# A change to a kernel

A Trainium2 kernel in Tile. Each change is traced through the code before it is run; then its result is given, and at the end why.

## The inputs

From the reference program:

~~~python
D_MODEL = 2048
BATCH = 1
SEQ = 256
DEPTH = 1
SSM_WIDTH = D_MODEL // 2
SSM_GROUP = 16
SSM_GROUPS = SSM_WIDTH // SSM_GROUP
SSM_STATE = 64
ATTN_WIDTH = D_MODEL - SSM_WIDTH
HEAD_DIM = 128
N_HEADS = ATTN_WIDTH // HEAD_DIM
DILATED_BRANCHES = ((128, 1), (512, 4), (2048, 16))
FFN_HIDDEN = ((8 * D_MODEL + 3 * 256 - 1) // (3 * 256)) * 256
IN_PROJ_WIDTH = SSM_WIDTH + 3 * ATTN_WIDTH
N_MOD = 6
DT_MIN = 1e-3
DT_MAX = 1e-1
NORM_EPS = 1e-6
MASK_VALUE = -1e30
kernel_name = "hybrid_s5_dilated_alibi_block"
_drawn_inputs = setup_inputs
def setup_inputs(seed: int = 0) -> dict:
    key = jax.random.key(seed)
    ks = jax.random.split(key, 24)
    f32 = jnp.float32
    nrm = lambda k, shape, s: jax.random.normal(k, shape, f32) * s
    D, G, N, C = D_MODEL, SSM_GROUPS, SSM_STATE, SSM_GROUP
    x = jax.random.normal(ks[0], (BATCH, SEQ, D), f32)
    c = jax.random.normal(ks[1], (BATCH, D), f32)
    w_ada = nrm(ks[2], (DEPTH, D, N_MOD * D), 0.5 * D ** -0.5)
    b_ada = nrm(ks[3], (DEPTH, N_MOD * D), 0.05)
    norm1_w = 1.0 + nrm(ks[4], (DEPTH, D), 0.02)
    w_in = nrm(ks[5], (DEPTH, D, IN_PROJ_WIDTH), D ** -0.5)
    ssm_a_re = -0.5 + nrm(ks[6], (DEPTH, G, N), 0.01)
    ssm_a_im = jnp.pi * jnp.arange(N, dtype=f32)[None, None, :] + nrm(ks[7], (DEPTH, G, N), 0.01)
    ssm_log_dt = jax.random.uniform(ks[8], (DEPTH, G), f32, math.log(DT_MIN), math.log(DT_MAX))
    ssm_b_re = nrm(ks[9], (DEPTH, G, N, C), (2 * C) ** -0.5)
    ssm_b_im = nrm(ks[10], (DEPTH, G, N, C), (2 * C) ** -0.5)
    ssm_c_re = nrm(ks[11], (DEPTH, G, C, N), (2 * N) ** -0.5)
    ssm_c_im = nrm(ks[12], (DEPTH, G, C, N), (2 * N) ** -0.5)
    ssm_d = nrm(ks[13], (DEPTH, G, C), 1.0)
    ssm_w_glu = nrm(ks[14], (DEPTH, SSM_WIDTH, SSM_WIDTH), SSM_WIDTH ** -0.5)
    q_norm_w = 1.0 + nrm(ks[15], (DEPTH, HEAD_DIM), 0.02)
    k_norm_w = 1.0 + nrm(ks[16], (DEPTH, HEAD_DIM), 0.02)
    w_out = nrm(ks[17], (DEPTH, D, D), D ** -0.5)
    norm2_w = 1.0 + nrm(ks[18], (DEPTH, D), 0.02)
    w_ffn_gate = nrm(ks[19], (DEPTH, D, FFN_HIDDEN), D ** -0.5)
    w_ffn_up = nrm(ks[20], (DEPTH, D, FFN_HIDDEN), D ** -0.5)
    w_ffn_down = nrm(ks[21], (DEPTH, FFN_HIDDEN, D), FFN_HIDDEN ** -0.5)
    return {"x": x, "c": c, "w_ada": w_ada, "b_ada": b_ada, "norm1_w": norm1_w,
            "w_in": w_in, "ssm_a_re": ssm_a_re, "ssm_a_im": ssm_a_im,
            "ssm_log_dt": ssm_log_dt, "ssm_b_re": ssm_b_re, "ssm_b_im": ssm_b_im,
            "ssm_c_re": ssm_c_re, "ssm_c_im": ssm_c_im, "ssm_d": ssm_d,
            "ssm_w_glu": ssm_w_glu, "q_norm_w": q_norm_w, "k_norm_w": k_norm_w,
            "w_out": w_out, "norm2_w": norm2_w, "w_ffn_gate": w_ffn_gate,
            "w_ffn_up": w_ffn_up, "w_ffn_down": w_ffn_down}
def setup_inputs(seed=0):
    import zlib
    import numpy as np
    out = dict(_drawn_inputs(seed))
    spreads = {}
    factors = {'norm1_w': 8.0,
     'ssm_a_re': 64.0,
     'ssm_a_im': 64.0,
     'ssm_log_dt': 64.0,
     'ssm_b_re': 64.0,
     'ssm_b_im': 64.0,
     'ssm_c_re': 64.0,
     'ssm_c_im': 64.0,
     'q_norm_w': 8.0,
     'k_norm_w': 8.0,
     'norm2_w': 8.0}
    for name, (base, spread) in spreads.items():
        noise = np.random.default_rng([zlib.crc32(name.encode()), seed]).standard_normal(out[name].shape)
        drawn = base * np.exp(spread * noise) if base else spread * noise
        out[name] = __import__('jax').numpy.asarray(drawn.astype(out[name].dtype))
    for name, factor in factors.items():
        out[name] = (out[name] * factor).astype(out[name].dtype)
    return out
~~~

## The kernel

This version passes the check below. Parts that the changes do not touch are left out, as marked.

~~~python
import math
from contextlib import ExitStack
import concourse.bass as bass
import concourse.tile as tile
from concourse import mybir
F32 = mybir.dt.float32
F32R = mybir.dt.float32r
I32 = mybir.dt.int32
AF = mybir.ActivationFunctionType
ALU = mybir.AluOpType
AX = mybir.AxisListType
PSUM = bass.MemoryType.PSUM
D = 2048
# ... lines 14 to 19 stand in the diff
               ("wq", 1), ("wk", 1), ("are", 32), ("aim", 32), ("ldt", 32), ("d", 32), ("id", 128)):
    COLS[_n] = (_w, _w + _k)
    _w += _k
NSM = _w
def body(tc, sm, tabs, bc, brow, x, wada, wg2, win, wglu, wout, wgate, wup, wdown, out):
    nc = tc.nc
    V, A, PE, G, SP = nc.vector, nc.scalar, nc.tensor, nc.gpsimd, nc.sync
    es = ExitStack()
    pool = lambda name, bufs=1, **k: es.enter_context(tc.tile_pool(name=name, bufs=bufs, **k))
    const = pool("const")
    ring = pool("ring")
    act = pool("act")
    xp = pool("xp")
    acc_p = pool("accp", space=PSUM)
    ms_p = pool("msp", space=PSUM)
# ... lines 35 to 41 stand in the diff
    ident = col("id")
    ones = const.tile([128, 128], F32, name="ones")
    V.memset(ones, 1.0)
    def rsqrt(pool_, v, n, tag):
        y = pool_.tile([128, n], F32, name="rsy" + tag)
        t = pool_.tile([128, n], F32, name="rst" + tag)
        V.tensor_scalar(out=y.bitcast(I32), in0=v.bitcast(I32), scalar1=1, scalar2=None, op0=ALU.arith_shift_right)
        V.tensor_scalar(out=y.bitcast(I32), in0=y.bitcast(I32), scalar1=-1, scalar2=0x5F3759DF, op0=ALU.mult, op1=ALU.add)
        for _ in range(4):
            V.tensor_tensor(out=t, in0=y, in1=y, op=ALU.mult)
            V.tensor_tensor(out=t, in0=t, in1=v, op=ALU.mult)
# ... lines 53 to 66 stand in the diff
    def mm_tok(ps, lhs, hl, j, first, last):
        hi, lo = hl
        for t in range(2):
            for n, (a, w) in enumerate(((0, hi), (0, lo), (1, hi))):
                PE.matmul(ps[:, t], lhsT=lhs(a, t), rhs=w[:, j], start=first and n == 0, stop=last and n == 2)
    s1 = ExitStack()
# ... lines 73 to 82 stand in the diff
    V.tensor_scalar(out=sc_t, in0=sc_t, scalar1=0.5, scalar2=0.5, op0=ALU.mult, op1=ALU.add)
    V.tensor_tensor(out=cs, in0=sc_t, in1=col("c"), op=ALU.mult)
# ... lines 85 to 119 stand in the diff
                PE.matmul(ps[32 * q:32 * q + 32], lhsT=c32[:, kc], rhs=wt[:, j], start=kc < 4, stop=kc >= 12)
            if h < 7:
                yield
        kind, b = divmod(blk, 4)
        ev = T2([128, 512], "adaev")
        A.copy(ev, ps)
        cols = slice(b * 4, b * 4 + 4)
# ... lines 127 to 133 stand in the diff
        else:
            pc = ms([128, 4], "adac")
            for j in range(4):
                PE.matmul(pc[:, j:j + 1], lhsT=ev[:, j * 128:(j + 1) * 128], rhs=ones[:, 0:1], start=True, stop=True)
            if kind in (0, 3):
                n, bn = ("sh1", "bsh1") if kind == 0 else ("sh2", "bsh2")
                V.tensor_tensor(out=gcol[n][:, cols], in0=pc, in1=col(bn)[:, cols], op=ALU.add)
            else:
                n, bn, wn = ("g1", "bsc1", "w1") if kind == 1 else ("g2", "bsc2", "w2")
                V.tensor_tensor(out=gcol[n][:, cols], in0=pc, in1=col(bn)[:, cols], op=ALU.add)
                V.scalar_tensor_tensor(out=gcol[n][:, cols], in0=gcol[n][:, cols], scalar=1.0, in1=col(wn)[:, cols],
                                       op0=ALU.add, op1=ALU.mult)
        yield
# ... lines 147 to 154 stand in the diff
        V.tensor_tensor(out=o, in0=a, in1=b, op=op)
    def ts(o, a, s1_, s2_, o0, o1=None):
        if o1 is None:
            V.tensor_scalar(out=o, in0=a, scalar1=s1_, scalar2=None, op0=o0)
        else:
            V.tensor_scalar(out=o, in0=a, scalar1=s1_, scalar2=s2_, op0=o0, op1=o1)
    dt_ = SC("dt"); ard = SC("ard"); th = SC("th"); tmpa = SC("ta"); tmpb = SC("tb"); tmpc = SC("tc"); tmpd = SC("td")
# ... lines 162 to 247 stand in the diff
                pb = pw[:, 1:4, r, pr].rearrange("p k q -> p q k").unsqueeze(3).to_broadcast([128, 4, 3, 16])
                tt(dst[:, e], pb, Bb, ALU.mult)
# ... lines 250 to 274 stand in the diff
                pb = pw[:, 1:5, r, pr].rearrange("p k q -> p q k").unsqueeze(3).to_broadcast([128, 4, 4, 16])
                tt(dst[:, e], pb, Cb, ALU.mult)
# ... lines 277 to 282 stand in the diff
        for Q in range(4):
            V.scalar_tensor_tensor(out=T[96:128, Q, 3], in0=ident[96:128, 96:128], scalar=col("d")[96:128, 4 * m + Q:4 * m + Q + 1],
                                   in1=pk[96:128, Q], op0=ALU.mult, op1=ALU.add)
        for i in range(3):
# ... lines 287 to 300 stand in the diff
                f = el[:, l, r, pr].unsqueeze(1).unsqueeze(3).to_broadcast([128, 2, 4, n])
                tt(dst[:, :, :, 0:n], E[:, :, :, 0:n], f, ALU.mult)
            tt(E[:, 0, :, n:2 * n], ea[:, 0, :, 0:n], eb[:, 1, :, 0:n], ALU.subtract)
# ... lines 304 to 313 stand in the diff
            ts(tmp[:, k], xnT[kc // 8][:, kc % 8], gcol["g1"][:, kc:kc + 1], gcol["sh1"][:, kc:kc + 1], ALU.mult, ALU.add)
# ... lines 315 to 323 stand in the diff
                        w = slice(c * 128, c * 128 + 128)
# ... lines 325 to 333 stand in the diff
            for i in range(4):
                src = uacc[b][32 * Q:32 * Q + 32].rearrange("p m (j i) -> p m i j", i=4)[:, :, i]
                (A.copy if (Q * 4 + i) % 2 else V.tensor_copy)(U[32 * i:32 * i + 32, 4 * b:4 * b + 4, Q], src)
    yT = [P8([128, 4, 2, 256], f"yT{i}", F32R) for i in range(2)]
    def ssm_batch(m):
        wv, te = wv_t[m], te_t[m]
        Vt = wv[:, 1]
        T = te[:, 0:512].rearrange("p (q r c) -> p q r c", q=4, r=4)
        E = te[:, 512:1024].rearrange("p (e q j) -> p e q j", e=2, q=4)
        S = ms([128, 2, 4, 64], "S")
# ... lines 344 to 371 stand in the diff
            for r in range(4):
                PE.matmul(yq[:, r], lhsT=T[:, Q, r], rhs=U[:, m, Q], start=r == 0, stop=False, skip_group_check=True,
                          tile_position=(0, 32 * Q))
            for r in range(4):
# ... lines 376 to 388 stand in the diff
        A.mul(dst[:, 0], yf, 0.5)
        V.scalar_tensor_tensor(out=dst[:, 1], in0=yf, scalar=0.5, in1=dst[:, 0].bitcast(F32), op0=ALU.mult, op1=ALU.subtract)
    dct = p1.tile([128, 2, 384], F32, name="dct")
# ... lines 392 to 398 stand in the diff
        psv = ps.rearrange("p t (h e) -> p t h e", h=4)
        A.activation(sq, psv, AF.Square)
        ssq = p2.tile([128, 8], F32, name="ssq", bufs=2)
# ... lines 402 to 410 stand in the diff
            tp = ms([128, 2, 256], "qtp")
            for h2 in range(2):
                for t in range(2):
# ... lines 414 to 489 stand in the diff
                    w = slice(c * 128, c * 128 + 128)
                    for n, (wt, a) in enumerate(((hl[0], 0), (hl[0], 1), (hl[1], 0))):
                        PE.matmul(z[:, c], lhsT=wt[:, j, w], rhs=yT[kc // 4][:, kc % 4, a], start=(kc == 0 and n == 0 and c % 2 == 0),
                                  stop=(kc == 7 and n == 2), skip_group_check=True)
            step()
        th_ = T4([128, 4, 256], "zth")
        A.activation(th_, z, AF.Tanh, scale=0.5)
        yy = T4([128, 4, 256], "zy")
        tt(yy, yT[nb][:, :, 0].bitcast(F32), yT[nb][:, :, 1].bitcast(F32), ALU.add)
        V.scalar_tensor_tensor(out=yy, in0=th_, scalar=1.0, in1=yy, op0=ALU.add, op1=ALU.mult)
        mt = act.tile([128, 4, 2, 256], F32R, name="mixS", tag="act", bufs=4)
        A.mul(mt[:, :, 0], yy, 0.5)
        V.scalar_tensor_tensor(out=mt[:, :, 1], in0=yy, scalar=0.5, in1=mt[:, :, 0].bitcast(F32), op0=ALU.mult, op1=ALU.subtract)
        mix.append(mt)
    x1 = [xp.tile([128, D], F32, name=f"x1{t}", tag="x", bufs=2) for t in range(2)]
# ... lines 505 to 511 stand in the diff
                mm_tok(ps, lambda a, t: src[:, kc % 4, a, t * 128:(t + 1) * 128], hl, j, kc == 0, kc == 15)
            step()
    def wout_post(ps, nb):
        ns = slice(nb * 512, nb * 512 + 512)
        for t in range(2):
            tmp = T2([128, 512], "xg")
            tt(tmp, ps[:, t], gate1["t"][:, ns], ALU.mult)
            tt(x1[t][:, ns], tmp, x1[t][:, ns], ALU.add)
            j2 = T2([128, 512], "xsq")
            A.activation(j2, x1[t][:, ns], AF.Square, accum_out=ss2[:, t, nb:nb + 1])
    ps0 = acc([128, 2, 512], "wo")
# ... lines 523 to 530 stand in the diff
    wout_part(ps0, 0, range(4, 6))
    wout_part(ps1, 1, range(4, 6))
    wout_part(ps0, 0, range(6, 8))
    wout_post(ps0, 0)
    wout_part(ps1, 1, range(6, 8))
    wout_post(ps1, 1)
    for _ in ada:
        pass
    for nb in (2, 3):
        ps = acc([128, 2, 512], "wo")
        wout_part(ps, nb, range(8))
        wout_post(ps, nb)
    sst = const.tile([128, 2], F32, name="sst")
    V.tensor_reduce(out=sst, in_=ss2, axis=AX.X, op=ALU.add)
# ... lines 545 to 547 left out
    for kg in range(4):
        xn = T4([128, 2, 512], "xn2")
# ... lines 550 to 552 left out
        for k2 in range(2):
            tp = ms([128, 2, 256], "xtp")
            for k in range(2):
                for t in range(2):
                    PE.transpose(tp[:, k, t * 128:(t + 1) * 128], xn[:, t, (k2 * 2 + k) * 128:(k2 * 2 + k + 1) * 128], ident)
            for k in range(2):
                kl = k2 * 2 + k
                kc = kg * 4 + kl
                f = T2([128, 256], "h2f")
                ts(f, tp[:, k], gcol["g2"][:, kc:kc + 1], gcol["sh2"][:, kc:kc + 1], ALU.mult, ALU.add)
                A.copy(h[:, kl, 0], f)
                tt(h[:, kl, 1], f, h[:, kl, 0].bitcast(F32), ALU.subtract)
        h2T.append(h)
    s1.close()
    s2 = ExitStack()
    f1 = s2.enter_context(tc.tile_pool(name="f1", bufs=1, reuse_waits="tile"))
# ... lines 569 to 582 stand in the diff
        for j in range(4):
            pb = ms([128, 512], "g2b")
            PE.matmul(pb, lhsT=ones, rhs=gate2[:, j * 512:(j + 1) * 512], start=True, stop=True)
            A.copy(gate2[:, j * 512:(j + 1) * 512], pb)
    for nb in range(NB_F):
        pss = []
# ... lines 589 to 595 stand in the diff
                if hf % 4 == 3 and nb >= 1:
# ... lines 597 to 606 stand in the diff
                for t in range(2):
                    PE.transpose(tp[:, k, t * 128:(t + 1) * 128], sg[:, t, (k2 * 2 + k) * 128:(k2 * 2 + k + 1) * 128], ident)
            split(at[:, 2 * k2:2 * k2 + 2], tp)
        aT.append(at)
    while g2q:
        g2step()
    g2fin()
    for nb in range(4):
# ... lines 615 to 626 stand in the diff
    s2.close()
    es.close()
def layout(inputs):
    import numpy as np
    f = lambda n: np.ascontiguousarray(inputs[n]).astype(np.float32, copy=False)
    ca = np.ascontiguousarray
    def tiles(w):
        K, N = w.shape
        return ca(w.reshape(K // 256, 2, 128, N // 512, 512).transpose(3, 0, 2, 1, 4).reshape(N // 512, K // 256, 128, 1024))
    colv = lambda v: v.reshape(-1, 128).T
    wada, bada = f("w_ada")[0], f("b_ada")[0].reshape(6, D)
    pairs = lambda a: a.reshape(32, 2, 64).transpose(1, 2, 0).reshape(128, 32)
    parts = {"c": colv(f("c")[0]), "w1": colv(f("norm1_w")[0]), "w2": colv(f("norm2_w")[0]),
# ... lines 640 to 650 left out
    bc = np.concatenate([bl(f("ssm_b_re")[0]), bl(f("ssm_b_im")[0]), cl(f("ssm_c_re")[0]), cl(f("ssm_c_im")[0])], 1)
    d = np.arange(256)[:, None] - np.arange(256)[None, :]
    mult = ((d >= 0) & (d <= 128)).astype(np.float32) + ((d >= 0) & (d % 4 == 0)) + ((d >= 0) & (d % 16 == 0))
    dist = np.where(mult > 0, -d, -1e36).astype(np.float32)
    mult = mult.astype(np.float32)
# ... lines 656 to 658 left out
    wg2 = ca(wada[:, 5 * D:].reshape(16, 128, 2, 1024).transpose(2, 0, 1, 3))
    return {"sm": sm, "tabs": ca(tabs), "bc": ca(bc), "brow": ca(bada[[2, 5]]), "x": f("x")[0].reshape(2, 128, D),
            "wada": wa, "wg2": wg2, "win": tiles(f("w_in")[0]), "wglu": tiles(f("ssm_w_glu")[0]), "wout": tiles(f("w_out")[0]),
            "wgate": tiles(f("w_ffn_gate")[0]), "wup": tiles(f("w_ffn_up")[0]), "wdown": tiles(f("w_ffn_down")[0])}
# ... lines 663 to 676 left out
~~~

## The check

Each version is built for the chip and then run in the instruction-level simulator with its race detector on. The run must end, and the outputs must be finite and agree with the reference within bounds. A version can fail by a data race, a semaphore race, a deadlock, NaN or inf, wrong values, a read of memory that it has not written, or a refusal by the build. The simulator fills memory that was never written with NaN and refuses most reads of bytes that still belong to an earlier tile. Tile gives a tile its slot at its first write; tiles of one tag take their slots in the order in which the code first writes them, while other ready work may be reordered; a deadlock over slots is found when the kernel is built.

## Change 1, to the kernel above

~~~diff
--- before.py
+++ after.py
@@ -14,6 +14,8 @@
 HID = 5632
 NB_F = HID // 512
 EPS = 1e-6
+LA = 3
+NTAB = 6
 COLS = {}
 _w = 0
 for _n, _k in (("c", 16), ("w1", 16), ("w2", 16), ("bsh1", 16), ("bsc1", 16), ("bsh2", 16), ("bsc2", 16),
@@ -35,7 +37,7 @@
     def acc(shape, name="acc"):
         return acc_p.tile(shape, F32, name=name, tag="acc", bufs=2)
     def ms(shape, name="ms"):
-        return ms_p.tile(shape, F32, name=name, tag="ms", bufs=4)
+        return ms_p.tile(shape, F32, name=name, tag="ms", bufs=3)
     smt = const.tile([128, NSM], F32, name="smt")
     A.dma_start(smt, sm)
     col = lambda n: smt[:, COLS[n][0]:COLS[n][1]]
@@ -53,14 +55,32 @@
             V.tensor_scalar(out=t, in0=t, scalar1=-0.5, scalar2=1.5, op0=ALU.mult, op1=ALU.add)
             V.tensor_tensor(out=y, in0=y, in1=t, op=ALU.mult)
         return y
-    def wsplit(src):
-        raw = ring.tile([128, 2, 512], F32, name="raw", bufs=4)
+    es.enter_context(tc.manual_schedule(engines={mybir.EngineType.SP}))
+    def load(src):
+        raw = ring.tile([128, 2, 512], F32, name="raw", bufs=6)
         SP.dma_start(raw.rearrange("p k n -> p (k n)"), src)
-        hi = ring.tile([128, 2, 512], F32R, name="whi", bufs=3)
-        lo = ring.tile([128, 2, 512], F32R, name="wlo", bufs=3)
-        A.copy(hi, raw)
-        V.tensor_tensor(out=lo, in0=raw, in1=hi.bitcast(F32), op=ALU.subtract)
-        return hi, lo
+        return raw
+    order = [win[b, kg * 2 + hf] for kg in range(4) for hf in range(2) for b in range(2)]
+    for b in range(2):
+        order += [win[blk, hf] for blk in (2 + b, 4 + b, 6 + b) for hf in range(8)]
+    order += [wglu[nb, hf] for nb in range(2) for hf in range(4)]
+    order += [wout[nb, hf] for nb, hfs in ((0, range(4)), (1, range(4)), (0, range(4, 6)), (1, range(4, 6)),
+                                           (0, range(6, 8)), (1, range(6, 8)), (2, range(8)), (3, range(8))) for hf in hfs]
+    order += [w[nb, hf] for nb in range(NB_F) for w in (wgate, wup) for hf in range(8)]
+    order += [wdown[nb, hf] for nb in range(4) for hf in range(22)]
+    order.reverse()
+    ready = []
+    def ahead(n):
+        while len(ready) < n and order:
+            raw = load(order.pop())
+            hi = ring.tile([128, 2, 512], F32R, name="whi", bufs=4)
+            lo = ring.tile([128, 2, 512], F32R, name="wlo", bufs=4)
+            A.copy(hi, raw)
+            V.tensor_tensor(out=lo, in0=raw, in1=hi.bitcast(F32), op=ALU.subtract)
+            ready.append((hi, lo))
+    def take():
+        ahead(LA)
+        return ready.pop(0)
     def split(dst, src):
         A.copy(dst[:, :, 0], src)
         V.tensor_tensor(out=dst[:, :, 1], in0=src, in1=dst[:, :, 0].bitcast(F32), op=ALU.subtract)
@@ -73,10 +93,18 @@
     sp1 = lambda name, bufs=1, **k: s1.enter_context(tc.tile_pool(name=name, bufs=bufs, **k))
     p1 = sp1("p1")
     p2 = sp1("p2")
-    P8 = lambda shape, name, dt=F32: p2.tile(shape, dt, name=name, tag="s8", bufs=7)
+    P8 = lambda shape, name, dt=F32: p2.tile(shape, dt, name=name, tag="s8", bufs=6)
     P4 = lambda shape, name, dt=F32: p2.tile(shape, dt, name=name, tag="s4", bufs=4)
     T4 = lambda shape, name: p2.tile(shape, F32, name=name, tag="t4", bufs=2)
-    T2 = lambda shape, name: p2.tile(shape, F32, name=name, tag="t2", bufs=5)
+    T2 = lambda shape, name: p2.tile(shape, F32, name=name, tag="t2", bufs=2)
+    def WK(name):
+        w = p2.tile([128, 3, 512], F32, name=name, tag="wk", bufs=2)
+        def part(i, *shape):
+            n = math.prod(shape)
+            names = "abcd"[:len(shape)]
+            v = w[:, i, 0:n]
+            return v.rearrange(f"p ({' '.join(names)}) -> p {' '.join(names)}", **dict(zip(names, shape)))
+        return part
     sc_t = p1.tile([128, 16], F32, name="sct")
     cs = const.tile([128, 16], F32, name="cs")
     A.activation(sc_t, col("c"), AF.Tanh, scale=0.5)
@@ -85,35 +113,12 @@
     c32 = p1.tile([128, 16, 32], F32, name="c32")
     V.memset(c32, 0.0)
     V.tensor_copy(c32[:, :, 0], cs)
-    xt = [xp.tile([128, D], F32, name=f"x{t}", tag="x", bufs=2) for t in range(2)]
-    for t in range(2):
-        A.dma_start(xt[t], x[t])
-    ss1 = p1.tile([128, 2], F32, name="ss1")
-    for t in range(2):
-        junk = P8([128, D], "junk")
-        A.activation(junk, xt[t], AF.Square, accum_out=ss1[:, t:t + 1])
-    V.tensor_scalar(out=ss1, in0=ss1, scalar1=1.0 / D, scalar2=EPS, op0=ALU.mult, op1=ALU.add)
-    rs1 = rsqrt(p1, ss1, 2, "a")
-    V.tensor_scalar(out=xt[0], in0=xt[0], scalar1=rs1[:, 0:1], scalar2=None, op0=ALU.mult)
-    A.mul(xt[1], xt[1], rs1[:, 1:2])
-    xnT = []
-    for h in range(2):
-        xn = P8([128, 8, 256], f"xnT{h}")
-        for q in range(4):
-            ps = ms([128, 2, 256], "tp")
-            for k in range(2):
-                kc = h * 8 + q * 2 + k
-                for t in range(2):
-                    PE.transpose(ps[:, k, t * 128:(t + 1) * 128], xt[t][:, kc * 128:(kc + 1) * 128], ident)
-            (A.copy if q % 2 else V.tensor_copy)(xn[:, 2 * q:2 * q + 2], ps)
-        xnT.append(xn)
     gcol = {n: const.tile([128, 16], F32, name=n) for n in ("g1", "sh1", "g2", "sh2")}
     gate1 = {}
     def ada_block(blk):
-        ps = ms([128, 512], "ada")
+        ps = ms_p.tile([128, 512], F32, name="ada", bufs=1)
         for h in range(8):
-            wt = p2.tile([128, 2, 512], F32, name="adaw", bufs=2)
-            SP.dma_start(wt.rearrange("p k n -> p (k n)"), wada[blk, h])
+            wt = load(wada[blk, h])
             for j in range(2):
                 kc = h * 2 + j
                 q = kc % 4
@@ -127,7 +132,7 @@
         if kind == 2:
             if b == 0:
                 gate1["t"] = P8([128, D], "gate1")
-            SP.dma_start(ev[1:2], brow[0:1, b * 512:(b + 1) * 512])
+            G.dma_start(ev[1:2], brow[0:1, b * 512:(b + 1) * 512])
             pb = ms([128, 512], "adab")
             PE.matmul(pb, lhsT=ones, rhs=ev, start=True, stop=True)
             A.copy(gate1["t"][:, b * 512:(b + 1) * 512], pb)
@@ -147,8 +152,30 @@
     def ada_stream(blks):
         for b in blks:
             yield from ada_block(b)
-    bct = P8([128, 4, 32, 16], "bct")
-    G.dma_start(bct.rearrange("p a b c -> p (a b c)"), bc)
+    ada = ada_stream([8, 9, 10, 11, 12, 13, 14, 15, 16, 17, 18, 19])
+    xt = [xp.tile([128, D], F32, name=f"x{t}", tag="x", bufs=2) for t in range(2)]
+    for t in range(2):
+        A.dma_start(xt[t], x[t])
+    xnT = []
+    def x_norm():
+        ss1 = p1.tile([128, 2], F32, name="ss1")
+        for t in range(2):
+            junk = P8([128, D], "junk")
+            A.activation(junk, xt[t], AF.Square, accum_out=ss1[:, t:t + 1])
+        V.tensor_scalar(out=ss1, in0=ss1, scalar1=1.0 / D, scalar2=EPS, op0=ALU.mult, op1=ALU.add)
+        rs1 = rsqrt(p1, ss1, 2, "a")
+        V.tensor_scalar(out=xt[0], in0=xt[0], scalar1=rs1[:, 0:1], scalar2=None, op0=ALU.mult)
+        A.mul(xt[1], xt[1], rs1[:, 1:2])
+        for h in range(2):
+            xn = P8([128, 8, 256], f"xnT{h}")
+            for q in range(4):
+                ps = ms([128, 2, 256], "tp")
+                for k in range(2):
+                    kc = h * 8 + q * 2 + k
+                    for t in range(2):
+                        PE.transpose(ps[:, k, t * 128:(t + 1) * 128], xt[t][:, kc * 128:(kc + 1) * 128], ident)
+                (A.copy if q % 2 else V.tensor_copy)(xn[:, 2 * q:2 * q + 2], ps)
+            xnT.append(xn)
     def SC(n, w=32):
         return p1.tile([128, w], F32, name="ss_" + n)
     def tt(o, a, b, op):
@@ -162,86 +189,119 @@
     pw = p1.tile([128, 5, 3, 32], F32, name="pw")
     rho4 = SC("rho4")
     el = p1.tile([128, 6, 2, 32], F32, name="el")
-    A.activation(dt_, col("ldt"), AF.Exp)
-    tt(ard, col("are"), dt_, ALU.mult)
-    tt(th, col("aim"), dt_, ALU.mult)
-    A.activation(tmpa, ard, AF.Exp)
-    A.activation(rho4, ard, AF.Exp, scale=4.0)
-    MAGIC = 12582912.0
-    C1 = 6.28125
-    C2 = 0.001934051513671875
-    C3 = 2 * math.pi - C1 - C2
-    ts(tmpb, th, 1.0 / (2 * math.pi), MAGIC, ALU.mult, ALU.add)
-    ts(tmpb, tmpb, MAGIC, None, ALU.subtract)
-    for cst in (C1, C2, C3):
-        V.scalar_tensor_tensor(out=th, in0=tmpb, scalar=-cst, in1=th, op0=ALU.mult, op1=ALU.add)
-    ts(th, th, 3.1415925, -3.1415925, ALU.min, ALU.max)
-    A.activation(tmpb, th, AF.Sin)
-    A.activation(tmpc, th, AF.Sin, scale=0.5)
-    tt(tmpc, tmpc, tmpc, ALU.mult)
-    ts(tmpc, tmpc, -2.0, 1.0, ALU.mult, ALU.add)
-    V.memset(pw[:, 0, 0], 1.0)
-    V.memset(pw[:, 0, 1], 0.0)
-    tt(pw[:, 1, 0], tmpa, tmpc, ALU.mult)
-    tt(pw[:, 1, 1], tmpa, tmpb, ALU.mult)
-    def csq(ore, oim, re, im):
-        tt(tmpd, re, im, ALU.mult)
-        tt(dt_, im, im, ALU.mult)
-        tt(ard, re, re, ALU.mult)
-        tt(ore, ard, dt_, ALU.subtract)
-        ts(oim, tmpd, 2.0, None, ALU.mult)
-    csq(pw[:, 2, 0], pw[:, 2, 1], pw[:, 1, 0], pw[:, 1, 1])
-    tt(tmpd, pw[:, 2, 0], pw[:, 1, 0], ALU.mult)
-    tt(dt_, pw[:, 2, 1], pw[:, 1, 1], ALU.mult)
-    tt(pw[:, 3, 0], tmpd, dt_, ALU.subtract)
-    tt(tmpd, pw[:, 2, 0], pw[:, 1, 1], ALU.mult)
-    tt(dt_, pw[:, 2, 1], pw[:, 1, 0], ALU.mult)
-    tt(pw[:, 3, 1], tmpd, dt_, ALU.add)
-    csq(pw[:, 4, 0], pw[:, 4, 1], pw[:, 2, 0], pw[:, 2, 1])
-    ts(pw[:, :, 2], pw[:, :, 1], -1.0, None, ALU.mult)
-    ts(bct[:, 3], bct[:, 3], -1.0, None, ALU.mult)
-    csq(th, tmpa, tmpc, tmpb)
-    csq(el[:, 0, 0], el[:, 0, 1], th, tmpa)
-    for l in range(5):
-        csq(el[:, l + 1, 0], el[:, l + 1, 1], el[:, l, 0], el[:, l, 1])
-    zr = SC("zr"); zi = SC("zi")
-    tt(tmpa, col("are"), col("are"), ALU.mult)
-    tt(tmpb, col("aim"), col("aim"), ALU.mult)
-    tt(tmpa, tmpa, tmpb, ALU.add)
-    V.reciprocal(tmpa, tmpa)
-    ts(tmpb, pw[:, 1, 0], -1.0, None, ALU.add)
-    tt(zr, tmpb, col("are"), ALU.mult)
-    tt(tmpc, pw[:, 1, 1], col("aim"), ALU.mult)
-    tt(zr, zr, tmpc, ALU.add)
-    tt(zr, zr, tmpa, ALU.mult)
-    tt(zi, pw[:, 1, 1], col("are"), ALU.mult)
-    tt(tmpc, tmpb, col("aim"), ALU.mult)
-    tt(zi, zi, tmpc, ALU.subtract)
-    tt(zi, zi, tmpa, ALU.mult)
-    b16 = lambda a: a.unsqueeze(2).to_broadcast([128, 32, 16])
-    bb0 = T4([128, 2, 32, 16], "bb0")
-    bb1 = T4([128, 2, 32, 16], "bb1")
-    for e in range(2):
-        tt(bb0[:, e], bct[:, e], b16(zr), ALU.mult)
-        tt(bb1[:, e], bct[:, e], b16(zi), ALU.mult)
-    tt(bct[:, 0], bb0[:, 0], bb1[:, 1], ALU.subtract)
-    tt(bct[:, 1], bb0[:, 1], bb1[:, 0], ALU.add)
+    bct = P8([128, 4, 32, 16], "bct")
+    def s5_consts():
+        SP.dma_start(bct.rearrange("p a b c -> p (a b c)"), bc)
+        MAGIC = 12582912.0
+        stt = lambda o, a_, sc, b_, o0, o1: V.scalar_tensor_tensor(out=o, in0=a_, scalar=sc, in1=b_, op0=o0, op1=o1)
+        def horner(o, x, cs_):
+            ts(o, x, cs_[-1], None, ALU.mult)
+            for c_ in cs_[-2:0:-1]:
+                stt(o, o, c_, x, ALU.add, ALU.mult)
+            ts(o, o, cs_[0], None, ALU.add)
+        fact = math.factorial
+        ki = p1.tile([128, 32], I32, name="ki")
+        def vexp(o, x, kf, r):
+            ts(r, x, -87.3, 88.7, ALU.max, ALU.min)
+            ts(kf, r, 1.0 / math.log(2.0), MAGIC, ALU.mult, ALU.add)
+            ts(kf, kf, MAGIC, None, ALU.subtract)
+            for cst in (0.693359375, math.log(2.0) - 0.693359375):
+                stt(r, kf, -cst, r, ALU.mult, ALU.add)
+            ts(ki, kf, 127.0, 8388608.0, ALU.add, ALU.mult)
+            horner(o, r, [1.0 / fact(n) for n in range(9)])
+            tt(o, o, ki.bitcast(F32), ALU.mult)
+            stt(o, x, -87.3, o, ALU.is_ge, ALU.mult)
+        vexp(dt_, col("ldt"), tmpa, tmpb)
+        tt(ard, col("are"), dt_, ALU.mult)
+        tt(th, col("aim"), dt_, ALU.mult)
+        vexp(tmpa, ard, tmpb, tmpc)
+        tt(rho4, tmpa, tmpa, ALU.mult)
+        tt(rho4, rho4, rho4, ALU.mult)
+        C1 = 6.28125
+        C2 = 0.001934051513671875
+        C3 = 2 * math.pi - C1 - C2
+        ts(tmpb, th, 1.0 / (2 * math.pi), MAGIC, ALU.mult, ALU.add)
+        ts(tmpb, tmpb, MAGIC, None, ALU.subtract)
+        for cst in (C1, C2, C3):
+            stt(th, tmpb, -cst, th, ALU.mult, ALU.add)
+        ts(th, th, 0.5, None, ALU.mult)
+        tt(tmpc, th, th, ALU.mult)
+        horner(tmpb, tmpc, [(-1.0) ** n / fact(2 * n + 1) for n in range(8)])
+        tt(tmpb, tmpb, th, ALU.mult)
+        horner(tmpd, tmpc, [(-1.0) ** n / fact(2 * n) for n in range(9)])
+        tt(tmpc, tmpb, tmpb, ALU.mult)
+        tt(tmpb, tmpb, tmpd, ALU.mult)
+        ts(tmpb, tmpb, 2.0, None, ALU.mult)
+        ts(tmpc, tmpc, -2.0, 1.0, ALU.mult, ALU.add)
+        V.memset(pw[:, 0, 0], 1.0)
+        V.memset(pw[:, 0, 1], 0.0)
+        tt(pw[:, 1, 0], tmpa, tmpc, ALU.mult)
+        tt(pw[:, 1, 1], tmpa, tmpb, ALU.mult)
+        def csq(ore, oim, re, im):
+            tt(tmpd, re, im, ALU.mult)
+            tt(dt_, im, im, ALU.mult)
+            tt(ard, re, re, ALU.mult)
+            tt(ore, ard, dt_, ALU.subtract)
+            ts(oim, tmpd, 2.0, None, ALU.mult)
+        csq(pw[:, 2, 0], pw[:, 2, 1], pw[:, 1, 0], pw[:, 1, 1])
+        tt(tmpd, pw[:, 2, 0], pw[:, 1, 0], ALU.mult)
+        tt(dt_, pw[:, 2, 1], pw[:, 1, 1], ALU.mult)
+        tt(pw[:, 3, 0], tmpd, dt_, ALU.subtract)
+        tt(tmpd, pw[:, 2, 0], pw[:, 1, 1], ALU.mult)
+        tt(dt_, pw[:, 2, 1], pw[:, 1, 0], ALU.mult)
+        tt(pw[:, 3, 1], tmpd, dt_, ALU.add)
+        csq(pw[:, 4, 0], pw[:, 4, 1], pw[:, 2, 0], pw[:, 2, 1])
+        ts(pw[:, :, 2], pw[:, :, 1], -1.0, None, ALU.mult)
+        ts(bct[:, 3], bct[:, 3], -1.0, None, ALU.mult)
+        csq(th, tmpa, tmpc, tmpb)
+        csq(el[:, 0, 0], el[:, 0, 1], th, tmpa)
+        for l in range(5):
+            csq(el[:, l + 1, 0], el[:, l + 1, 1], el[:, l, 0], el[:, l, 1])
+        zr = SC("zr"); zi = SC("zi")
+        tt(tmpa, col("are"), col("are"), ALU.mult)
+        tt(tmpb, col("aim"), col("aim"), ALU.mult)
+        tt(tmpa, tmpa, tmpb, ALU.add)
+        V.reciprocal(tmpa, tmpa)
+        ts(tmpb, pw[:, 1, 0], -1.0, None, ALU.add)
+        tt(zr, tmpb, col("are"), ALU.mult)
+        tt(tmpc, pw[:, 1, 1], col("aim"), ALU.mult)
+        tt(zr, zr, tmpc, ALU.add)
+        tt(zr, zr, tmpa, ALU.mult)
+        tt(zi, pw[:, 1, 1], col("are"), ALU.mult)
+        tt(tmpc, tmpb, col("aim"), ALU.mult)
+        tt(zi, zi, tmpc, ALU.subtract)
+        tt(zi, zi, tmpa, ALU.mult)
+        b16 = lambda a: a.unsqueeze(2).to_broadcast([128, 32, 16])
+        bb0 = T4([128, 2, 32, 16], "bb0")
+        bb1 = T4([128, 2, 32, 16], "bb1")
+        for e in range(2):
+            tt(bb0[:, e], bct[:, e], b16(zr), ALU.mult)
+            tt(bb1[:, e], bct[:, e], b16(zi), ALU.mult)
+        tt(bct[:, 0], bb0[:, 0], bb1[:, 1], ALU.subtract)
+        tt(bct[:, 1], bb0[:, 1], bb1[:, 0], ALU.add)
     HV = ((slice(0, 64), slice(0, 16)), (slice(64, 128), slice(16, 32)))
     wv_t, te_t = {}, {}
+    te_x = {}
+    def te_for(m):
+        if m not in (4, 5):
+            return P4([128, 1024], "te")
+        if m == 4:
+            te_x[0] = xp.tile([128, 2, 1024], F32, name="te45", tag="x", bufs=2)
+        return te_x[0][:, m - 4]
     def ssm_tables(m):
         pr = slice(4 * m, 4 * m + 4)
         Bm = bct[:, 0:2, pr]
         Cm = bct[:, 2:4, pr]
         wv = P8([128, 2, 4, 2, 4, 32], f"wv")
-        te = P4([128, 1280], "te")
+        te = te_for(m)
         wv_t[m], te_t[m] = wv, te
         wst = T4([128, 4, 2, 4, 32], "wst")
         G.memset(wst, 0.0)
         for e in range(2):
             for ps_, cs_ in HV:
                 V.tensor_copy(wst[ps_, :, e, 3, cs_], Bm[ps_, e])
-        ta = T2([128, 2, 4, 3, 16], "wta")
-        tb = T2([128, 2, 4, 3, 16], "wtb")
+        wk = WK("wkt")
+        ta, tb = wk(0, 2, 4, 3, 16), wk(1, 2, 4, 3, 16)
         for e in range(2):
             Bb = Bm[:, e].unsqueeze(2).to_broadcast([128, 4, 3, 16])
             for dst, r in ((ta, 0), (tb, 1)):
@@ -250,25 +310,26 @@
         for ps_, cs_ in HV:
             tt(wst[ps_, :, 0, 0:3, cs_], ta[ps_, 0, :, ::-1], tb[ps_, 1, :, ::-1], ALU.subtract)
             tt(wst[ps_, :, 1, 0:3, cs_], ta[ps_, 1, :, ::-1], tb[ps_, 0, :, ::-1], ALU.add)
+        yield
         for h in range(2):
             ps = ms([128, 4, 128], "wtp")
             for q2 in range(2):
                 for e in range(2):
                     PE.transpose(ps[:, q2 * 2 + e], wst[:, h * 2 + q2, e].rearrange("p i c -> p (i c)"), ident)
             A.copy(wv[:, 0, 2 * h:2 * h + 2].rearrange("p q e i c -> p (q e) (i c)"), ps)
-        c0 = T2([128, 4, 2, 32], "c0")
+        c0 = wk(2, 4, 2, 32)
         G.memset(c0, 0.0)
         for ps_, cs_ in HV:
             for e in range(2):
                 V.tensor_copy(c0[ps_, :, e, cs_], Cm[ps_, e])
+        yield
         pk = ms([128, 4, 32], "pk")
         for Q in range(4):
             for e in range(2):
                 PE.matmul(pk[:, Q], lhsT=wst[:, Q, e].rearrange("p i c -> p (i c)"), rhs=c0[:, Q, e], start=e == 0, stop=e == 1)
         Vt = wv[:, 1]
         G.memset(Vt, 0.0)
-        va = T2([128, 2, 4, 4, 16], "va")
-        vb = T2([128, 2, 4, 4, 16], "vb")
+        va, vb = wk(0, 2, 4, 4, 16), wk(1, 2, 4, 4, 16)
         for e in range(2):
             Cb = Cm[:, e].unsqueeze(2).to_broadcast([128, 4, 4, 16])
             for dst, r in ((va, 0), (vb, 2)):
@@ -277,6 +338,7 @@
         for ps_, cs_ in HV:
             tt(Vt[ps_, :, 0, :, cs_], va[ps_, 0], vb[ps_, 1], ALU.subtract)
             tt(Vt[ps_, :, 1, :, cs_], va[ps_, 1], vb[ps_, 0], ALU.add)
+        yield
         T = te[:, 0:512].rearrange("p (q r c) -> p q r c", q=4, r=4)
         G.memset(T[:, :, 0:3], 0.0)
         V.tensor_copy(T[:, :, 3], pk)
@@ -287,14 +349,11 @@
             V.tensor_copy(T[32 * i:32 * i + 32, :, 2], T[32 * i + 32:32 * i + 64, :, 3])
         V.tensor_copy(T[0:64, :, 1], T[64:128, :, 3])
         V.tensor_copy(T[0:32, :, 0], T[96:128, :, 3])
-        dec = te[:, 1024:1280].rearrange("p (q j) -> p q j", q=4)
-        G.tensor_copy(dec, rho4[:, pr].unsqueeze(2).to_broadcast([128, 4, 64]))
-        G.memset(dec[:, :, 0:1], 0.0)
+        yield
         E = te[:, 512:1024].rearrange("p (e q j) -> p e q j", e=2, q=4)
         V.memset(E[:, 0, :, 0:1], 1.0)
         V.memset(E[:, 1, :, 0:1], 0.0)
-        ea = T2([128, 2, 4, 32], "ea")
-        eb = T2([128, 2, 4, 32], "eb")
+        ea, eb = wk(0, 2, 4, 32), wk(1, 2, 4, 32)
         for l in range(6):
             n = 1 << l
             for dst, r in ((ea, 0), (eb, 1)):
@@ -304,10 +363,7 @@
             tt(E[:, 1, :, n:2 * n], ea[:, 1, :, 0:n], eb[:, 0, :, 0:n], ALU.add)
     uacc = [acc([128, 4, 256], f"uacc{i}") for i in range(2)]
     hT = []
-    tabs_done = 0
-    for kg in range(4):
-        for _ in ada_stream([kg, 4 + kg]):
-            pass
+    def make_h(kg):
         tmp = T4([128, 4, 256], "htmp")
         for k in range(4):
             kc = kg * 4 + k
@@ -315,9 +371,11 @@
         h = act.tile([128, 4, 2, 256], F32R, name="hT", tag="act", bufs=4)
         split(h, tmp)
         hT.append(h)
+    def u_units(kg):
+        h = hT[kg]
         for hf in range(2):
             for b in range(2):
-                hl = wsplit(win[b, kg * 2 + hf])
+                hl = take()
                 for j in range(2):
                     k = hf * 2 + j
                     for c in range(4):
@@ -325,9 +383,25 @@
                         for n, (wt, a) in enumerate(((hl[0], 0), (hl[0], 1), (hl[1], 0))):
                             PE.matmul(uacc[b][:, c], lhsT=wt[:, j, w], rhs=h[:, k, a], start=(kg == 0 and k == 0 and n == 0 and c % 2 == 0),
                                       stop=(kg == 3 and k == 3 and n == 2), skip_group_check=True)
-        if kg >= 1:
-            ssm_tables(tabs_done)
-            tabs_done += 1
+                        if c % 2:
+                            yield
+    def tabs_early():
+        for m in range(NTAB):
+            yield from ssm_tables(m)
+    tab_gen = tabs_early()
+    for _ in ada_stream([0, 4]):
+        pass
+    x_norm()
+    s5_consts()
+    for kg in range(4):
+        make_h(kg)
+        ahead(4)
+        a_ = ada_stream([kg + 1, kg + 5]) if kg < 3 else ada
+        u_ = u_units(kg)
+        for n, _ in enumerate(u_):
+            next(a_, None)
+            if kg >= 1 or n >= 8:
+                next(tab_gen, None)
     U = xp.tile([128, 8, 4, 64], F32, name="U", tag="x", bufs=2)
     for b in range(2):
         for Q in range(4):
@@ -344,28 +418,29 @@
         for Q in range(4):
             for e in range(2):
                 PE.matmul(S[:, e, Q], lhsT=wv[:, 0, Q, e].rearrange("p i c -> p (i c)"), rhs=U[:, m, Q], start=True, stop=True)
+        yield
         Er = E[:, 0].unsqueeze(1).to_broadcast([128, 2, 4, 64])
         Ei = E[:, 1].unsqueeze(1).to_broadcast([128, 2, 4, 64])
-        a = T2([128, 2, 4, 64], "ra")
-        b = T2([128, 2, 4, 64], "rb")
+        wk = WK("wks")
+        a, b, s = (wk(i, 2, 4, 64) for i in range(3))
         tt(a, S, Er, ALU.mult)
         tt(b, S, Ei, ALU.mult)
-        s = T2([128, 2, 4, 64], "rs")
         tt(s[:, 0], a[:, 0], b[:, 1], ALU.add)
         tt(s[:, 1], a[:, 1], b[:, 0], ALU.subtract)
-        g = T2([128, 2, 4, 64], "rg")
-        fl = lambda z: z.rearrange("p q j -> p (q j)")
+        yield
+        g, a2, b2 = a, b, s
         for e in range(2):
-            V.tensor_tensor_scan(out=fl(g[:, e]), data0=te[:, 1024:1280], data1=fl(s[:, e]), initial=0.0,
-                                 op0=ALU.mult, op1=ALU.add)
-        a2 = T2([128, 2, 4, 64], "ra2")
-        b2 = T2([128, 2, 4, 64], "rb2")
+            for Q in range(4):
+                V.tensor_tensor_scan(out=g[:, e, Q], data0=rho4[:, 4 * m + Q:4 * m + Q + 1].to_broadcast([128, 64]), data1=s[:, e, Q],
+                                     initial=0.0, op0=ALU.mult, op1=ALU.add)
         tt(a2, g, Er, ALU.mult)
         tt(b2, g, Ei, ALU.mult)
-        hp = T2([128, 2, 4, 64], "hp")
+        hp = g
         V.memset(hp[:, :, :, 0:1], 0.0)
         tt(hp[:, 0, :, 1:64], a2[:, 0, :, 0:63], b2[:, 1, :, 0:63], ALU.subtract)
         tt(hp[:, 1, :, 1:64], a2[:, 1, :, 0:63], b2[:, 0, :, 0:63], ALU.add)
+        yield
+        yield
         y = ms([128, 4, 64], "y")
         for Q in range(4):
             yq = y[32 * Q:32 * Q + 32]
@@ -376,13 +451,15 @@
                 for e in range(2):
                     PE.matmul(yq[:, r], lhsT=Vt[:, Q, e, r], rhs=hp[:, e, Q], start=False, stop=e == 1, skip_group_check=True,
                               tile_position=(0, 32 * Q))
-        ysb = T2([128, 64, 4], "ysb")
+        yield
+        ysb, t1 = wk(1, 64, 4), wk(2, 64, 4)
         A.copy(ysb, y.rearrange("p r j -> p j r"))
-        t1 = T2([128, 64, 4], "gl")
         A.activation(t1, ysb, AF.Square)
+        yield
         ts(t1, t1, 0.044715, 1.0, ALU.mult, ALU.add)
         tt(t1, t1, ysb, ALU.mult)
         A.activation(t1, t1, AF.Tanh, scale=math.sqrt(2.0 / math.pi))
+        yield
         V.scalar_tensor_tensor(out=ysb, in0=t1, scalar=1.0, in1=ysb, op0=ALU.add, op1=ALU.mult)
         dst = yT[m // 4][:, m % 4]
         yf = ysb.rearrange("p j r -> p (j r)")
@@ -392,7 +469,7 @@
     G.dma_start(dct.rearrange("p a n -> p (a n)"), tabs)
     wqs = p1.tile([128, 1], F32, name="wqs")
     ts(wqs, col("wq"), 128.0 ** -0.5, None, ALU.mult)
-    vt = xp.tile([128, 2, 2, 512], F32, name="vt", tag="x", bufs=2)
+    vt = P8([128, 2, 2, 512], "vt")
     qkT, mixA = {}, {}
     def qk_post(b, which, ps):
         sq = T4([128, 2, 4, 128], "sq")
@@ -402,9 +479,11 @@
         V.tensor_reduce(out=ssq, in_=sq.rearrange("p t h e -> p (t h) e"), axis=AX.X, op=ALU.add)
         ts(ssq, ssq, 1.0 / 128, EPS, ALU.mult, ALU.add)
         r = rsqrt(p2, ssq, 8, "q")
+        yield
         qn = T4([128, 2, 4, 128], "qn")
         tt(qn.rearrange("p t h e -> p (t h) e"), psv.rearrange("p t h e -> p (t h) e"),
            r.unsqueeze(2).to_broadcast([128, 8, 128]), ALU.mult)
+        yield
         if which == 0:
             qkT[b] = P8([128, 2, 4, 256], f"qkT")
         for hh in range(2):
@@ -414,76 +493,99 @@
                     PE.transpose(tp[:, h2, t * 128:(t + 1) * 128], qn[:, t, hh * 2 + h2], ident)
             A.activation(qkT[b][:, which, 2 * hh:2 * hh + 2], tp, AF.Copy, scale=(wqs if which == 0 else col("wk"))[:, 0:1])
     def head(b, h):
-        if h == 0:
+        if b not in mixA:
             mixA[b] = P8([128, 4, 2, 256], f"mixA", F32R)
         q, k = qkT[b][:, 0, h], qkT[b][:, 1, h]
         S = ms([128, 384], "sc")
         PE.matmul(S[:, 0:128], lhsT=q[:, 0:128], rhs=k[:, 0:128], start=True, stop=True)
         PE.matmul(S[:, 128:384], lhsT=q[:, 128:256], rhs=k, start=True, stop=True)
-        sb = T2([128, 384], "asb")
+        yield
+        if b == 1 and h % 2:
+            wk = WK("wkh")
+            sb, e = wk(0, 384), wk(1, 384)
+        else:
+            hd = p2.tile([128, 2, 384], F32, name="hd", bufs=1)
+            sb, e = hd[:, 0], hd[:, 1]
         V.scalar_tensor_tensor(out=sb, in0=dct[:, 0], scalar=2.0 ** -(4 * b + h + 1), in1=S, op0=ALU.mult, op1=ALU.add)
         st = p2.tile([128, 4], F32, name="ast", bufs=3)
         parts = (slice(0, 128), slice(128, 384))
         for t in range(2):
             V.tensor_reduce(out=st[:, t:t + 1], in_=sb[:, parts[t]], axis=AX.X, op=ALU.max)
         ts(st[:, 0:2], st[:, 0:2], -1.0, None, ALU.mult)
-        e = T2([128, 384], "ae")
+        yield
         for t in range(2):
             A.activation(e[:, parts[t]], sb[:, parts[t]], AF.Exp, bias=st[:, t:t + 1])
+        yield
         for t in range(2):
             V.scalar_tensor_tensor(out=sb[:, parts[t]], in0=e[:, parts[t]], scalar=1.0, in1=dct[:, 1, parts[t]], op0=ALU.mult,
                                    op1=ALU.mult, accum_out=st[:, 2 + t:3 + t])
         V.reciprocal(st[:, 2:4], st[:, 2:4])
         for t in range(2):
             A.mul(e[:, parts[t]], sb[:, parts[t]], st[:, 2 + t:3 + t])
+        yield
         tp = ms([128, 384], "ptp")
         PE.transpose(tp[:, 0:128], e[:, 0:128], ident)
         PE.transpose(tp[:, 128:256], e[:, 128:256], ident)
         PE.transpose(tp[:, 256:384], e[:, 256:384], ident)
-        pT = T2([128, 384], "apT")
+        pT = sb
         A.copy(pT, tp)
+        yield
         o = ms([128, 256], "ao")
         hs = slice(h * 128, h * 128 + 128)
         PE.matmul(o, lhsT=vt[:, b, 0, hs], rhs=pT[:, 0:256], start=True, stop=False)
         PE.matmul(o[:, 128:256], lhsT=vt[:, b, 1, hs], rhs=pT[:, 256:384], start=False, stop=True)
+        yield
         A.copy(mixA[b][:, h, 0], o)
         V.tensor_tensor(out=mixA[b][:, h, 1], in0=o, in1=mixA[b][:, h, 0].bitcast(F32), op=ALU.subtract)
-    ada = ada_stream([8, 9, 10, 11, 12, 13, 14, 15, 16, 17, 18, 19])
-    bgq = []
+    lanes = [[], [], [], []]
+    def advance():
+        for ln in lanes:
+            while ln:
+                try:
+                    next(ln[0])
+                    break
+                except StopIteration:
+                    ln.pop(0)
+    def flush(which):
+        while any(lanes[i] for i in which):
+            for i in which:
+                while lanes[i]:
+                    try:
+                        next(lanes[i][0])
+                        break
+                    except StopIteration:
+                        lanes[i].pop(0)
     def step():
         next(ada, None)
-        if bgq:
-            bgq.pop(0)()
-    from functools import partial
+        advance()
+    for _ in tab_gen:
+        pass
     for m in range(8):
-        if m >= tabs_done:
-            bgq.append(partial(ssm_tables, m))
-        else:
-            bgq.append(lambda: None)
-        bgq += [lambda: None, partial(ssm_batch, m), lambda: None]
+        if m >= NTAB:
+            lanes[m % 2].append(ssm_tables(m))
+        lanes[m % 2].append(ssm_batch(m))
     for b in range(2):
         for which, blk in ((0, 2 + b), (1, 4 + b), (2, 6 + b)):
             ps = acc([128, 2, 512], "qkv")
             for hf in range(8):
-                hl = wsplit(win[blk, hf])
+                hl = take()
                 for j in range(2):
                     kc = hf * 2 + j
                     mm_tok(ps, lambda a, t: hT[kc // 4][:, kc % 4, a, t * 128:(t + 1) * 128], hl, j, kc == 0, kc == 15)
                 step()
             if which < 2:
-                qk_post(b, which, ps)
+                lanes[2].append(qk_post(b, which, ps))
             else:
+                flush([2, 3])
                 A.copy(vt[:, b], ps)
                 for h in range(4):
-                    bgq.append(partial(head, b, h))
-                    bgq.append(lambda: None)
+                    lanes[2 + h % 2 * b].append(head(b, h))
     mix = []
-    while len(bgq) > 8:
-        bgq.pop(0)()
+    flush([0, 1])
     for nb in range(2):
         z = acc([128, 4, 256], "z")
         for hf in range(4):
-            hl = wsplit(wglu[nb, hf])
+            hl = take()
             for j in range(2):
                 kc = hf * 2 + j
                 for c in range(4):
@@ -505,7 +607,7 @@
     ss2 = const.tile([128, 2, 4], F32, name="ss2")
     def wout_part(ps, nb, hfs):
         for hf in hfs:
-            hl = wsplit(wout[nb, hf])
+            hl = take()
             for j in range(2):
                 kc = hf * 2 + j
                 src = mix[kc // 4]
@@ -523,8 +625,7 @@
     wout_part(ps0, 0, range(0, 4))
     ps1 = acc([128, 2, 512], "wo")
     wout_part(ps1, 1, range(0, 4))
-    while bgq:
-        bgq.pop(0)()
+    flush([2, 3])
     mix += [mixA[0], mixA[1]]
     for t in range(2):
         G.dma_start(x1[t], x[t])
@@ -569,14 +670,13 @@
     aT = []
     gate2 = f1.tile([128, D], F32, name="gate2")
     V.memset(gate2, 0.0)
-    SP.dma_start(gate2[0:1], brow[1:2])
+    G.dma_start(gate2[0:1], brow[1:2])
     g2q = [(b, k) for b in range(2) for k in range(16)]
     def g2step():
         if not g2q:
             return
         b, k = g2q.pop(0)
-        wt = f1.tile([128, 1024], F32, name="g2w", bufs=2)
-        SP.dma_start(wt, wg2[b, k])
+        wt = load(wg2[b, k]).rearrange("p k n -> p (k n)")
         g = gate2[:, b * 1024:(b + 1) * 1024]
         V.scalar_tensor_tensor(out=g, in0=wt, scalar=cs[:, k:k + 1], in1=g, op0=ALU.mult, op1=ALU.add)
     def g2fin():
@@ -589,7 +689,7 @@
         for wsrc in (wgate, wup):
             ps = acc([128, 2, 512], "ff")
             for hf in range(8):
-                hl = wsplit(wsrc[nb, hf])
+                hl = take()
                 for j in range(2):
                     kc = hf * 2 + j
                     mm_tok(ps, lambda a, t: h2T[kc // 4][:, kc % 4, a, t * 128:(t + 1) * 128], hl, j, kc == 0, kc == 15)
@@ -597,10 +697,13 @@
                     g2step()
             pss.append(ps)
             if len(pss) == 1:
-                sg = f1.tile([128, 2, 512], F32, name="sg", bufs=2)
+                sg = f1.tile([128, 2, 512], F32, name="sg", tag="sg", bufs=2)
                 A.activation(sg, ps, AF.Silu)
         tt(sg, sg, pss[1], ALU.mult)
-        at = f1.tile([128, 4, 2, 256], F32R, name="aT", tag="aT", bufs=NB_F)
+        if nb < NB_F - 1:
+            at = f1.tile([128, 4, 2, 256], F32R, name="aT", tag="aT", bufs=NB_F - 1)
+        else:
+            at = act.tile([128, 4, 2, 256], F32R, name="aT", tag="act", bufs=4)
         for k2 in range(2):
             tp = ms([128, 2, 256], "atp")
             for k in range(2):
@@ -615,12 +718,12 @@
         ps = acc([128, 2, 512], "dn")
         ns = slice(nb * 512, nb * 512 + 512)
         for hf in range(22):
-            hl = wsplit(wdown[nb, hf])
+            hl = take()
             for j in range(2):
                 kc = hf * 2 + j
                 mm_tok(ps, lambda a, t: aT[kc // 4][:, kc % 4, a, t * 128:(t + 1) * 128], hl, j, kc == 0, kc == 43)
         for t in range(2):
-            o = f1.tile([128, 512], F32, name="o", bufs=2)
+            o = f1.tile([128, 512], F32, name="o", tag="sg", bufs=2)
             tt(o, ps[:, t], gate2[:, ns], ALU.mult)
             tt(o, o, x1[t][:, ns], ALU.add)
             A.dma_start(out[t, :, ns], o)
~~~

### Trace

1. Hunks in order.
- `LA = 3`, `NTAB = 6` are added.
- `ms` goes from 4 to 3 PSUM slots. "ada" gets its own slot.
- SP becomes manually scheduled. `raw` has 6 slots, `whi`/`wlo` 4 each, and `order`/`ahead`/`take` replace `wsplit`.
- `P8` (tag "s8") goes from 7 to 6, `T2` from 5 to 2. `WK` (tag "wk", 2 x 6 KiB) is added.
- `adaw` is replaced by `load`. `brow` moves to the GpSimd queue.
- `x_norm` and `s5_consts` become functions. `Exp`/`Sin` become Vector polynomials.
- `te` shrinks to 1024 columns. Tables 4 and 5 share `te45` in tag "x".
- `ssm_tables`, `ssm_batch`, `qk_post` and `head` become generators, driven by `tab_gen` and `lanes`. The scan reads `rho4` by broadcast.
- `vt` moves to s8. The last `aT` goes to tag "act", `o` to "sg", and `g2w` to `load`.

2. PSUM: does it fit? `acc` is [128,2,512] F32, 4 KiB, so two slots take 4 banks. `ms` takes 3 and "ada" 1, which makes 8 of 8.

3. SBUF in the first phase, in bytes per partition.
- s8 49152, s4 16384, t4 8192, t2 4096, wk 12288, hd 3072.
- ring 24576+16384+16384, act 32768, xp 16384. The running sum is 199680.
- p1: c32 2048, dct 3072, pw 1920, el 1536, small tiles about 1600, so about 10176.
- const about 2460 and small p2 tiles about 224.
- The total is about 212540 against about 208 KiB. It fits narrowly, with left-out lines able to add a few small tiles.

4. Does `vexp` survive the scaled inputs? `ldt` is 64 times a value in [-6.9, -2.3], so at most about -147.
- `r` is clamped to -87.3, `kf` is -126, and `ki` is 1*8388608, whose bits are 2^-126. The Horner sum is near 1.04.
- `stt(o, x, -87.3, o, ALU.is_ge, ALU.mult)` then multiplies by 0. So `dt_` is 0, as fp32 exp of -147 also gives.
- For `ard` = -0, `kf` is 0, `ki` holds 1.0 and `tmpa` is 1. `th` is 0, so sine is 0 and cosine 1. All is finite.

5. Does `order` match the takes? `u_units` takes hf, then b, for each kg. The list has `for kg ... for hf ... for b`. QKV is (2+b, 4+b, 6+b) per b, the `wout` list follows the six partial calls and then blocks 2 and 3, and gate precedes up per nb. These agree.

6. How are tables paced?
- `u_units` yields on odd `c`: 2 hf x 2 b x 2 j x 2 = 16 per kg.
- `ssm_tables` has four yields, so table k begins at `next` number 4k+1.
- kg=0 gives 8 nexts (`n >= 8`) and kg=1 gives 16, numbers 9 to 24. So tables 2, 3, 4 and 5 all start inside kg=1, at n=0, 4, 8 and 12.

7. Slots of s8, in write order: junk, junk, xnT0, xnT1, bct, wv0, wv1, wv2, wv3, wv4, wv5.
- The junks are freed in `x_norm`.
- xnT0 is last read by `make_h(1)`, since `xnT[kc // 8]` covers kc 0..7. That precedes kg=1's units, so wv3 can have its slot.
- Now xnT1, bct, wv0, wv1, wv2 and wv3 hold all six. wv0..3 are read by `ssm_batch`, which needs `U` and so all four kg. bct is still read by tables 6 and 7.
- So wv4, first written in table 4 at kg=1, n=9 or just after, must wait for xnT1. Its last readers are `make_h(2)` and `make_h(3)`, later in the code.

8. Can `make_h(2)` run ahead of the blocked wv4 write? ACT and GpSimd are not under `manual_schedule`, so it might. It reads `gcol["g1"][:, kc:kc + 1]` for kc 8..11, which block 6 writes (kind 1, b=2). In kg=1 `a_` is `ada_stream([2, 6])`. Each block has 8 yields, so block 2 ends at n=7 and block 6 at n=15. There it allocates `pc = ms([128, 4], "adac")`.

9. Order of tag "ms" in kg=1 from n=9: wtp4 (h=0), wtp4 (h=1), pk4 at n=10, wtp5 (h=0) and wtp5 (h=1) at n=13, pk5 at n=14, adac of block 6 at n=15. There are three slots.
- Both wtp4 tiles are read only by `A.copy(wv[:, 0, 2 * h:2 * h + 2]...`, whose destination is wv4. They keep two slots.
- pk4 takes the third and frees it through `V.tensor_copy(T[:, :, 3], pk)`, which needs only `te45`.
- wtp5 (h=0) takes that slot. Its copy goes to wv5, which comes after wv4 in s8.
- wtp5 (h=1) has no slot, and adac of block 6 is behind it.

10. The circle closes. wv4 waits for xnT1, xnT1 for `make_h(2)`, that for block 6's `gcol`, that for an ms slot behind wtp5 (h=1), that for a wtp copy, and that for wv4. Reordering other ready work does not help, because order within a tag is fixed and every holder is in the circle.

11. Would the count work once xnT1 were gone? bct plus wv0..wv5 is 7 tiles for 6 slots, so wv5 would still wait for `ssm_batch(0)`. `gate1`, first written in kg=3, and `yT` queue behind wv5 in the same tag. `NTAB = 6` is therefore over budget in a second way.

12. SP order: bct's load follows the 16 loads of blocks 0 and 4, and its s8 slot is free at that point, so SP adds no earlier block.

13. Other places, briefly. `g, a2, b2 = a, b, s` reuses wk parts: `a2` overwrites `b` after `s` is built, and `b2` overwrites `s` after the scans read it. `hp = g` is written after a2 and b2 have read `g`. `U` takes the second "x" slot beside `te45`. `brow` on GpSimd writes `ev[1:2]` after `A.copy(ev, ps)`, ordered by the tile's tracked dependencies.

14. Weighing. Space fits narrowly, and the arithmetic looks sound. The circle over s8 and ms during kg=1 does not depend on timing and is met while the schedule is being built, before any value exists. The forecast is a deadlock over slots found by the build.

Verdict before the run: it deadlocks (chance of passing: 5 in 100).

### Result

The version deadlocked.

~~~text
DeadlockException: Deadlock detected!
Tile te_2932 (needed by I-3163, InstMemset from kernel.py::354) is waiting for a slot of tag 's4' of pool 'p2' (bufs=4); all of that tag's slots are held by te_563, te_698, te_857, te_986.
Tile wv_1129 (needed by I-1192, InstMemset from kernel.py::331) is waiting for a slot of tag 's8' of pool 'p2' (bufs=6); all of that tag's slots are held by bct_111, wv_562, wv_697, wv_856, wv_985, xnT1_250.
Tile wtp_1296 (needed by I-1297, InstMatmult from kernel.py::318) is waiting for a slot of tag 'ms' of pool 'msp' (bufs=3); all of that tag's slots are held by wtp_1156, wtp_1162, wtp_1290.
Tile whi_1502 (needed by I-1504, InstTensorCopy from kernel.py::78) is waiting for a slot of tag 'whi' (without tag= or offset=, a tile's tag is its name) of pool 'ring' (bufs=4); all of that tag's slots are held by whi_1088, whi_1224, whi_1375, whi_1381.
Tile adaev_1593 (needed by I-1594, InstTensorCopy from kernel.py::130) is waiting for a slot of tag 't2' of pool 'p2' (bufs=2); all of that tag's slots are held by adaev_1345, adaev_1492.
Tile raw_1649 (needed by I-1650, InstDMACopy from kernel.py::61) is waiting for a slot of tag 'raw' (without tag= or offset=, a tile's tag is its name) of pool 'ring' (bufs=6); all of that tag's slots are held by raw_1500, raw_1547, raw_1610, raw_1616, raw_1629, raw_1639.
Tile ada_1628 (needed by I-1631, InstMatmult from kernel.py::125) is waiting for a slot of tag 'ada' (without tag= or offset=, a tile's tag is its name) of pool 'msp' (bufs=1); all of that tag's slots are held by ada_1512.
If the tiles on a line above must be live at the same time, raise bufs= for their tag or give some of them another tag.
  line 777, in kernel: nc = program(arrays)
  line 771, in program: with tile.TileContext(nc) as tc:
~~~

## Trying a fix

Steps 7 to 11 found it: wv_1129 lacks an "s8" slot while xnT1_250 waits behind wtp_1296. `NTAB = 6` is the line. Four early tables leave room for `gate1`; tables 6 and 7 must then be emitted before `vt` and `mixA` queue, hence the wider `flush`.

~~~diff
--- before.py
+++ after.py
@@ -16,5 +16,5 @@
 EPS = 1e-6
 LA = 3
-NTAB = 6
+NTAB = 4
 COLS = {}
 _w = 0
@@ -577,5 +577,5 @@
                 lanes[2].append(qk_post(b, which, ps))
             else:
-                flush([2, 3])
+                flush(range(4))
                 A.copy(vt[:, b], ps)
                 for h in range(4):
~~~

`wv3` takes xnT0's slot, `gate1` takes xnT1's after `make_h(3)`, and tables 4 and 5 follow `ssm_batch` 2 and 3. The new risk is seven s8 tiles when `wv7` comes; it waits only for `bct`, whose last Vector reads need neither `wv7` nor an ms slot. The second K and V blocks still need `qk_post` reordered to free "acc". No space is added, so passing is likely. Chance of passing: 77 in 100.

The patched version passed the check.

The run confirms that both hunks together clear the circle for the check; the patched version was not run on a chip. `NTAB = 4` gives up two of the six early tables. The wider `flush` drains the remaining tables and batches before the first heads instead of among them; no run tested that hunk alone. "The second K and V blocks" is wrong: only V waits for `qk_post`, since K takes the slot freed by `A.copy(vt[:, b], ps)`.

## Why change 1 failed

The rule is the statement under "The check" that tiles of one tag are first written in code order: a tile's first write must not wait for a reader whose own inputs stand behind that write. Before the change the code kept to it here: `xnT0`, `xnT1`, `bct` and three early `wv` were six tiles for seven "s8" slots, so each table's `wv` copies could empty their "ms" tiles.

On a chip. The build stops while the instructions are being ordered, so no program exists and nothing reaches a chip.

The trace in hindsight. Steps 7, 9 and 10 decided it, and the message bears out their lists of holders. The counts hold when redone: 16 yields per `kg`, tables 2 to 5 starting at n = 0, 4, 8 and 12, block 6 ending at n = 15. The failing build confirms that `pk` of table 4 had released its slot, since a wtp tile of table 5 holds one. Step 9 names too few readers of `pk`: the `V.scalar_tensor_tensor` calls with `in1=pk[96:128, Q]` read it after that copy, and for table 4 their outputs also lie in `te45`, so the step's conclusion stands. Step 3 rested partly on left-out lines; that build stopped on slots, not space. Step 11's second excess, `bct` plus six `wv` in six slots, was not run alone: the patched version builds four tables early and so avoids both.

To carry over. When a change writes tiles of a shared tag earlier or cuts that tag's slots, list that tag's live tiles in first-write order at each step. Then check whether the instruction that would free a slot waits, directly or through slots of another tag, for the blocked write.
